# A change to a kernel

A Trainium2 kernel in raw Bass. Each change is traced through the code before it is run; then its result is given, and at the end why.

## The inputs

From the reference program:

~~~python
D_MODEL = 1024
BATCH = 1
SEQ = 256
DEPTH = 2
DEC_BATCH = 1
DEC_SEQ = 512
PAST_LEN = 128
GRID_W = 64
N_MEM = 256
BLOCK = 128
EPS = 1e-6
ROPE_THETA = 10000.0
NEG_INF = -1e30
A_HEADS = 8
A_KV_HEADS = 2
A_HEAD_DIM = 64
A_GROUP = A_HEADS // A_KV_HEADS
A_Q = A_HEADS * A_HEAD_DIM
A_KV = A_KV_HEADS * A_HEAD_DIM
B_HEADS = 8
B_Q_RANK = 384
B_KV_RANK = 256
B_NOPE = 64
B_ROPE = 32
B_V = 64
B_QK = B_NOPE + B_ROPE
C_HEADS = 8
C_KV_HEADS = 2
C_HEAD_DIM = 64
C_GROUP = C_HEADS // C_KV_HEADS
C_WINDOW = 128
C_Q = C_HEADS * C_HEAD_DIM
C_KV = C_KV_HEADS * C_HEAD_DIM
X_HEADS = 4
X_HEAD_DIM = 64
X_Q = X_HEADS * X_HEAD_DIM
N_BRANCH = 4
N_EXPERTS = 16
EC_FACTOR = 2
D_EXPERT = 1024
A_WIDTH = A_Q + 2 * A_KV
B_WIDTH = B_Q_RANK + B_KV_RANK + B_ROPE
C_WIDTH = C_Q + 2 * C_KV
X_WIDTH = X_Q
IN_A = 0
IN_B = IN_A + A_WIDTH
IN_C = IN_B + B_WIDTH
IN_X = IN_C + C_WIDTH
IN_G = IN_X + X_WIDTH
IN_WIDTH = IN_G + N_BRANCH * D_MODEL
BR_A = 0
BR_B = BR_A + A_Q
BR_X = BR_C + C_Q
~~~

The reference program's inputs, by name, type and shape:

~~~text
x_prompt: float32 [1, 256, 1024]
x_sample: float32 [1, 512, 1024]
mem_prompt: float32 [1, 256, 1024]
mem_sample: float32 [1, 256, 1024]
norm1_g: float32 [2, 1024]
w_in: float32 [2, 1024, 6560]
a_q_norm: float32 [2, 64]
a_k_norm: float32 [2, 64]
b_q_a_norm: float32 [2, 384]
b_w_q_b: float32 [2, 384, 768]
b_kv_a_norm: float32 [2, 256]
b_w_kv_b: float32 [2, 256, 1024]
b_q_norm: float32 [2, 96]
b_k_norm: float32 [2, 96]
c_q_norm: float32 [2, 64]
c_k_norm: float32 [2, 64]
c_sink: float32 [2, 8]
x_q_norm: float32 [2, 64]
x_k_norm: float32 [2, 64]
mem_norm_g: float32 [2, 1024]
w_mem_kv: float32 [2, 1024, 512]
w_branch: float32 [2, 1792, 1024]
w_out: float32 [2, 1024, 1024]
norm2_g: float32 [2, 1024]
w_router: float32 [2, 1024, 16]
w_gate_up: float32 [2, 16, 1024, 2048]
w_down: float32 [2, 16, 1024, 1024]
~~~

## The kernel

This version passes the check below. Parts that the changes do not touch are left out, as marked.

~~~python
from contextlib import ExitStack
import concourse.bass as bass
from concourse import mybir
F32 = mybir.dt.float32
F32R = mybir.dt.float32r
U32 = mybir.dt.uint32
ALU = mybir.AluOpType
ACT = mybir.ActivationFunctionType
AX = mybir.AxisListType
P = 128
DEPTH = 2
D = 1024
KD = D // P
SEQS = [(0, 2), (2, 4)]
NT = 6
NTOK = NT * P
# ... lines 17 to 21 left out
NE = 16
# ... lines 23 to 27 left out
SLOT = KD * CW
# ... lines 29 to 40 left out
TILES = (2, 3, 4, 5, 0, 1)
# ... lines 42 to 44 left out
NSAMPLE = 4
# ... lines 46 to 48 left out
class Signal:
    def __init__(self, sem, n, unit=1, lead=LEAD):
        self.sem, self.n, self.unit, self.lead = sem, n, unit, lead
    def start(self, eng):
        if self.lead:
            eng.sem_inc(self.sem, self.lead * self.unit)
    def at(self, layer, k):
        return (layer * self.n + k + 1 + self.lead) * self.unit
class Branch:
    def __init__(self, name, its, heads, rows, unit0, hs0, pair0, prep0, nprep):
# ... lines 59 to 61 left out
        for pair in range(heads // 2):
            for s, (t0, n) in enumerate(SEQS):
# ... lines 64 to 70 left out
    def nkt(self, s):
        return 2 if self.name == "X" else SEQS[s][1]
    def window(self, u):
# ... lines 74 to 76 left out
        t -= SEQS[s][0]
        k0 = max(0, t - 1)
        return k0, min(self.nkt(s), t + 2) - k0
    def key_tile(self, s):
        return 2 * s if self.name == "X" else SEQS[s][0]
# ... lines 82 to 103 left out
def gate_plan(slots):
    cost = [n + 32 for _, _, n in GPARTS for _ in range(3 * KD)]
    steps = [(i, m) for i in range(4) for m in range(3 * KD)]
# ... lines 107 to 113 left out
def gate_slots(name, chunk, chunks):
    per, front = PER[name], FRONT[name] if chunk == 0 else 0
    first, behind = FIRST[name] if chunk == 0 else 0, int(chunk == chunks - 1)
    plan, done = gate_plan(per + front + first + behind)
    def unit(i):
        return i - front if i < front else max(0, i - front - first)
# ... lines 120 to 128 left out
FIRST = {"A": 1, "B": 1, "C": 2, "X": 1}
# ... lines 130 to 138 left out
def build(nc, x_in, mem_in, w, gains, tables, y_prompt, y_sample):
    ctx = ExitStack()
    with ctx:
        def sb(name, shape, dt=F32):
            return ctx.enter_context(nc.sbuf_tensor(name, shape, dt))
# ... lines 144 to 150 left out
        x_acc = nc.dram_tensor("x_acc", [NTOK, D], F32)
        h_rows = nc.dram_tensor("h_rows", [NTOK, D], F32)
        o_rows = nc.dram_tensor("o_rows", [12 * P, NTOK], F32)
        g_cols = nc.dram_tensor("g_cols", [4 * D, NTOK], F32)
# ... lines 155 to 181 left out
        wr = sb("wr", [P, KD, NE])
# ... lines 183 to 207 left out
        rows_region = region("rows_region", 2 * KD * NTOK * 4)
# ... lines 209 to 230 left out
        hT_hi = take("hT_hi", [P, KD, NTOK], F32R)
        hT_lo = take("hT_lo", [P, KD, NTOK], F32R)
        take = rows_region()
        X2 = take("X2", [P, NT, D])
        g_n2 = take("g_n2", [P, D])
        H2 = take("H2", [P, 2, D])
        nscr2 = take("nscr2", [P, D])
        H2T = take("H2T", [P, KD, P])
        affT = take("affT", [NE, NTOK])
        take = rows_region()
        take("before_G", [P, NT, D])
        G = take("G", [P, 2, 4, NTOK])
        take = rows_region()
        XS = take("XS", [CAP, D])
        xsT_hi = take("xsT_hi", [P, KD, CAP], F32R)
        xsT_lo = take("xsT_lo", [P, KD, CAP], F32R)
        sg = take("sg", [CAP, 2, 512])
        act_s = take("act_s", [CAP, DE])
        aT_hi = take("aT_hi", [P, KD, CAP], F32R)
        aT_lo = take("aT_lo", [P, KD, CAP], F32R)
# ... lines 251 to 256 left out
        memT_hi = take("memT_hi", [P, KD, MT * P], F32R)
        memT_lo = take("memT_lo", [P, KD, MT * P], F32R)
# ... lines 259 to 262 left out
        cT = take("cT", [P, 5, NTOK])
        OS = take("OS", [P, NTOK])
        QT = take("QT", [P, 2, NTOK])
        KT = take("KT", [P, 2, NTOK])
# ... lines 267 to 277 left out
        take("before_KC1", [P, 3 * NTOK])
# ... lines 279 to 281 left out
        Q4 = take("Q4", [P, 4, NTOK], F32R)
        junk = take("junk", [P, QR + KVR])
        take("before_VL2", [P, 5 * NTOK - 4 * NTOK - QR - KVR + NTOK])
        VL2 = take("VL2", [P, NT, 2 * HD], F32R)
        OSB = take("OSB", [P, NTOK])
        K2 = take("K2", [P, 2, NTOK], F32R)
# ... lines 288 to 291 left out
        take("before_VLX", [P, 14 * NTOK + 192])
# ... lines 293 to 302 left out
        o_raw0 = take("o_raw0", [P, 4, NTOK])
        o_hi0 = take("o_hi0", [P, 4, NTOK], F32R)
        o_raw1 = take("o_raw1", [P, 4, NTOK])
        oX = take("oX", [P, 2, NTOK])
        o_hi1 = take("o_hi1", [P, 4, NTOK], F32R)
        oX_hi = take("oX_hi", [P, 2, NTOK], F32R)
        mT = take("mT", [P, KD, NTOK])
        gp = take("gp", [P, 2, NTOK])
        take = arena()
        o_lo0 = take("o_lo0", [P, 4, NTOK], F32R)
        take("before_o_lo1", [P, 4, NTOK])
        o_lo1 = take("o_lo1", [P, 4, NTOK], F32R)
        oX_lo = take("oX_lo", [P, 2, NTOK], F32R)
        take("before_mT_lo", [P, 6, NTOK])
        mT_lo = take("mT_lo", [P, KD, NTOK], F32R)
        take = arena()
        mT_hi = take("mT_hi", [P, KD, NTOK], F32R)
        wo_hi0 = take("wo_hi0", [P, 4, 512], F32R)
        wo_hi3a = take("wo_hi3a", [P, 2, 512], F32R)
        take("before_wo_hi1", [P, 2 * NTOK])
# ... lines 323 to 358 left out
        bank = [ctx.enter_context(nc.psum_tensor(f"bank{i}", [P, 512], F32)) for i in range(8)]
# ... lines 360 to 371 left out
        passed = {e: ctx.enter_context(nc.semaphore(f"passed_{e}")) for e in ("act", "pool", "pe", "dve", "sp")}
# ... lines 373 to 442 left out
        mt_hi = sig("mt_hi", KD)
        mt_lo = sig("mt_lo", KD)
# ... lines 445 to 453 left out
        r2_normed = sig("r2_normed", 6)
        x_out = dma_sig("x_out", 6)
        h_out = [dma_sig(f"h_out{i}", 3) for i in range(2)]
# ... lines 457 to 462 left out
        aff_t = sig("aff_t", 2)
        aff_ev = sig("aff_ev", 1)
# ... lines 465 to 471 left out
        xs_t = sig("xs_t", 2 * NE)
        xs_hi = sig("xs_hi", 2 * NE)
# ... lines 474 to 504 left out
        def o_of(br, h, s):
            t0, nt = SEQS[s]
# ... lines 507 to 510 left out
        def o_bank(h, s, rows):
            return bank[5][rows, 0:SEQS[s][1] * P]
# ... lines 513 to 530 left out
        def _(sp):
            def load_w(l, j, src, width, rows=KD):
# ... lines 533 to 552 left out
            for l in range(DEPTH):
# ... lines 554 to 568 left out
                for n in range(3):
                    src = (x_acc if l else x_in)[2 * n * P:2 * (n + 1) * P, :]
# ... lines 571 to 635 left out
                sp.sem_inc(passed["sp"], 1)
# ... lines 637 to 644 left out
                def load_gates(p):
                    sp.dma_start(G[:, p % 2], g_cols[:, :].rearrange("(b q p) n -> p b q n", p=P, q=KD)
# ... lines 647 to 661 left out
                for i in range(2):
                    sp.wait_ge(fg_out[i].sem, fg_out[i].at(l, 2 * NGATE - 1))
                    sp.sem_inc(passed["sp"], 1)
                load_gates(0)
                load_gates(1)
                load_out(0)
                load_out(1)
                sp.wait_ge(s_x0, 16)
                sp.dma_start(X2[:], x_acc[:, :].rearrange("(t p) n -> p t n", p=P)).then_inc(x_in2.sem, 16)
                for p in range(6):
                    sp.wait_ge(br_mm.sem, br_mm.at(l, 8 * p + 7))
                    if p + 2 < MWEIGHTS:
                        load_branch(p + 2)
                    if p == 1:
                        load_o(2)
                    if p == 5:
                        load_out(2)
                        load_out(3)
                    sp.wait_ge(br_ev.sem, br_ev.at(l, 8 * p + 7))
                    load_gates(p + 2)
                sp.wait_ge(br_ev.sem, br_ev.at(l, 63))
                sp.dma_start(g_n2[:], gains["norm2_g"][bass.ds(l, 1), :].to_broadcast([P, D])).then_inc(gn2_in.sem, 16)
                def load_pair_m(ex, i):
                    r, c = i % 2 * 512, i // 2 * DE
                    sp.dma_start(mraw[:, i], kpn(w["w_gate_up"][bass.ds(ex, 1), r:r + 512, c:c + DE]))\
                      .then_inc(m_in_pair[i].sem, 16)
                def load_down(ex, i):
                    r, c = i // 2 * 512, i % 2 * 512
                    sp.dma_start(m_raw(8 + i), kpn(w["w_down"][bass.ds(ex, 1), r:r + 512, c:c + 512]))\
                      .then_inc(m_in_down[i].sem, 16)
                def m_loads(e):
                    for pos in range(4, MPOS):
                        ex = sp.snap(l * NE + e + 1)
                        sp.wait_ge(m_used.sem, m_used.at(l, e * MPOS + pos))
                        if pos < 8:
                            load_pair_m(ex, m_pair(pos))
                        else:
                            load_down(ex, pos - 8)
                for i, t in enumerate(TILES):
                    if i == NT - 1:
                        sp.wait_ge(out_mm.sem, out_mm.at(l, 11))
                        for n in range(3):
# ... lines 704 to 710 stand in the diff
                    load_down(l * NE, i)
                with sp.Fori(0, NE - 1) as e:
                    m_loads(e)
            sp.wait_ge(y_done.sem, y_done.at(DEPTH - 1, NE - 1))
            sp.dma_start(y_prompt, x_acc[0:2 * P, :]).then_inc(s_out, 16)
            sp.dma_start(y_sample, x_acc[2 * P:NTOK, :]).then_inc(s_out, 16)
            sp.wait_ge(s_out, 32)
        @block.gpsimd
        def _(pool):
            start_signals(pool, 0)
            pool.memset(ones[:], 1.0)
            pool.memset(eps_t[:], EPS)
            pool.drain()
            pool.affine_select(out=ident[:], in_=ones[:], compare_op=ALU.is_equal, fill=0.0, base=0,
                               pattern=[[-1, P]], channel_multiplier=1).then_inc(s_cst, 1)
            pool.wait_ge(xin_in[4].sem, (LEAD + 1) * 16)
            pool.dma_start(x_acc[:, :], x_in).then_inc(s_x0, 16)
            for t, src in ((cosB, "cosB"), (sinB, "sinB"), (ndist, "ndist"), (slopes, "slopes")):
                pool.dma_start(t[:], tables[src]).then_inc(s_tab, 16)
            def norm_p(l, br, it):
                nu = len(br.units)
                for u, (h, s, t, last) in enumerate(br.units):
                    pool.wait_ge(p_rec.sem, p_rec.at(l, br.unit0 + it * nu + u))
                    pool.sem_inc(passed["pool"], 1)
                    n = br.window(u)[1] * P
                    pool.tensor_scalar(PR[:, u % 3, 0:n], PR[:, u % 3, 0:n], prec[:, u % 4:u % 4 + 1], 1.0,
                                       ALU.mult, ALU.mult).then_inc(p_norm.sem, 1)
            for l in range(DEPTH):
                for name in "ABC":
                    for it in range(BR[name].its):
                        norm_p(l, BR[name], it)
                norm_p(l, BR["X"], 0)
                for i in [*range(16), 16, 18, 20, 22]:
                    c = i % 8
                    pool.wait_ge(br_ev.sem, br_ev.at(l, 17 + 2 * i))
                    pool.tensor_tensor(mT[:, c, :], mT[:, c, :], gp[:, i % 2, :], ALU.add).then_inc(acc_made.sem, 1)
                def gather(e, col):
                    pool.tensor_copy(ig[:], idxT[:, bass.ds(col, 1)]).then_inc(ig_ok.sem, 1)
                    pool.wait_ge(ig_ok.sem, ig_ok.at(l, e - 1))
                    pool.sem_inc(passed["pool"], 1)
                    pool.indirect_dma_start(XS[:], None, h_rows[:, :], bass.IndirectOffsetOnAxis(ap=ig[:], axis=0))\
                        .then_inc(xs_in.sem, 16)
# ... lines 753 to 760 stand in the diff
                    .then_inc(xs_in.sem, 16)
                pool.tensor_copy(isc[:], idxT[:, 0:1]).then_inc(first_sent.sem, 1)
                def expert(e, first, last):
                    if not last:
                        col = 1 if first else pool.snap(e + 1)
                        pool.wait_ge(xs_t.sem, xs_t.at(l, 2 * e + 1))
                        pool.sem_inc(passed["pool"], 1)
                        gather(e + 1, col)
                    if not first:
                        pool.wait_ge(y_out.sem, y_out.at(l, e - 1))
                        pool.sem_inc(y_done.sem, 1)
                    col = e if first or last else pool.snap(e)
# ... lines 773 to 778 stand in the diff
                                            compute_op=ALU.add).then_inc(y_out.sem, 16)
                    if last:
                        pool.wait_ge(y_out.sem, y_out.at(l, e))
                        pool.sem_inc(y_done.sem, 1)
                expert(0, True, False)
                with pool.Fori(1, NE - 1) as e:
                    expert(e, False, False)
                expert(NE - 1, False, True)
        @block.scalar
        def _(act):
            def hi_gemm(l, slot, k, used, last_use):
                act.wait_ge(w_in_slot[slot].sem, w_in_slot[slot].at(l, k))
                act.wait_ge(used.sem, used.at(l, last_use))
                act.activation(whi[:, slot, :], wraw[:, slot, :], ACT.Copy).then_inc(hi_made.sem, 1)
            def hi_quarter(l, i, slot, k, used, last_use, part):
                if i == 0:
                    act.wait_ge(w_in_slot[slot].sem, w_in_slot[slot].at(l, k))
                    act.sem_inc(passed["act"], 1)
                    act.wait_ge(used.sem, used.at(l, last_use))
                c = slice(i * 512, (i + 1) * 512)
                act.activation(whi[:, slot, c], wraw[:, slot, c], ACT.Copy).then_inc(hi_part.sem, 1)
            def gate_copy(l, g, i):
                n = GPARTS[i][2]
                act.wait_ge(fg_mm.sem, fg_mm.at(l, 4 * g + i))
                act.wait_ge(fg_out[i % 2].sem, fg_out[i % 2].at(l, 2 * g + i // 2 - 1))
                act.activation(fgs[:, i % 2, 0:n], gate_banks[i % 2][:, 0:n], ACT.Copy).then_inc(fg_ev.sem, 1)
            def hi_moe(l, e, pos):
                loaded = m_in_pair[m_pair(pos)] if pos < 8 else m_in_down[pos - 8]
                act.wait_ge(loaded.sem, loaded.at(l, e))
                act.wait_ge(m_used.sem, m_used.at(l, e * MPOS + pos - WSLOTS))
                act.activation(m_hi(pos), m_raw(pos), ACT.Copy).then_inc(hi_made.sem, 1)
            def row_squares(l, n):
                act.wait_ge(xin_in[n].sem, xin_in[n].at(l, 0))
                act.sem_inc(passed["act"], 1)
                for i in (2 * n, 2 * n + 1):
                    act.activation(xin[:, MT, :] if l and n < 2 else nscr[:], xin[:, i, :], ACT.Square,
                                   accum_out=row_ss[:, i:i + 1])
                    act.drain()
            def row_roots(l, n):
                i = slice(2 * n, 2 * n + 2)
                act.activation(row_rt[:, i], row_ss[:, i], ACT.Sqrt, bias=eps_t[:, 0:1], scale=1.0 / D).then_inc(row_root.sem, 1)
            def mem_copy(l, g):
                c = g // MT
                act.wait_ge(mem_mm.sem, mem_mm.at(l, g))
                act.activation(mkv[:, g % MT, c * CW:(c + 1) * CW], bank[4 + (g + 2) % 4][:, 0:CW], ACT.Copy)\
                   .then_inc(mem_ev.sem, 1)
            def row_high(l, i):
                act.wait_ge(row_turned.sem, row_turned.at(l, i))
                to, c = row_turned_to(i, True)
                for h in range(2):
                    ins = act.activation(to[:, 4 * h:4 * h + 4, c],
                                         row_bank(i, h)[:].rearrange("p (k n) -> p k n", k=4), ACT.Copy)
                ins.then_inc(row_hi.sem, 1)
            def z_copy(l, j, t):
# ... lines 833 to 835 left out
                if j < 5:
                    act.activation(Z[:, j - 2, t, :], b[:, 0:256], ACT.Copy).then_inc(z_ev.sem, 1)
                elif j < 7:
                    act.activation(ZB[:, t, (j - 5) * 256:(j - 4) * 256], b[:, 0:256], ACT.Copy).then_inc(z_ev.sem, 1)
                else:
                    act.activation(ZB[:, t, 512:640], b[:, 0:128], ACT.Copy)
                    act.activation(krope[:, t, :], b[:, 128:160], ACT.Copy).then_inc(z_ev.sem, 1)
# ... lines 843 to 853 left out
            def prep_copies(l, k0, parts):
                for i, (dst, rows, cols) in enumerate(parts):
                    act.wait_ge(prep_t.sem, prep_t.at(l, k0 + i))
                    act.activation(dst, prep_banks[i % 3][0:rows, 0:cols], ACT.Copy)\
# ... lines 858 to 880 left out
            def out_half(l, br, it, u):
# ... lines 882 to 886 left out
                act.activation(o_of(br, h, s), o_bank(h, s, slice(HD, P)), ACT.Copy).then_inc(o_half.sem, 1)
            def v_high(l, br, it):
                act.activation(v_parts(br)[:][..., 0:HD], v_raw(br, it), ACT.Copy).then_inc(v_hi.sem, 1)
            def o_high(l, b, k):
                if b < 3:
                    act.wait_ge(o_in[b].sem, o_in[b].at(l, 0))
                    act.sem_inc(passed["act"], 1)
                raw, hi, _ = o_parts(b)
                act.activation(hi[:, k, :], raw[:, k, :], ACT.Copy).then_inc(oc_hi.sem, 1)
            def merge_high(l, u):
                if u in (13, 15, 17, 19):
                    i = (u - 13) // 2
                    if i == 0:
                        act.wait_ge(mw_in[0].sem, mw_in[0].at(l, 0))
                        act.sem_inc(passed["act"], 1)
                        act.wait_ge(fg_mm.sem, fg_mm.at(l, 4 * 14 + 3))
                    raw, hi, _ = m_weight(0)
                    act.activation(hi[:, i, :], raw[:, i, :], ACT.Copy).then_inc(mw_hi.sem, 1)
                if u in (14, 16, 18, 20):
                    o_high(l, 0, (u - 14) // 2)
            def attend(l, br, it, halves):
# ... lines 908 to 933 left out
                for u, (h, s, t, last) in enumerate(br.units):
# ... lines 935 to 939 left out
                    t0, _ = SEQS[s]
# ... lines 941 to 943 left out
                    act.activation(PH[:, k0:k0 + n, (t - t0) * P:(t - t0 + 1) * P],
                                   bank[3 + u % 2][:, 0:n * P].rearrange("p (k n) -> p k n", k=n), ACT.Copy)\
# ... lines 946 to 967 left out
            def turned_ac(l, br, it):
                k0 = it * br.nprep + br.prep0
                prep_copies(l, k0, [(K2[:, 0, c:c + n], P, n) for c, n in ((0, 512), (512, 256))])
                for i in range(2, 6):
# ... lines 972 to 974 left out
                    act.activation(Q4[0:HD, 2 * j, c:c + n], b[0:HD, 0:n], ACT.Copy)
                    act.activation(Q4[HD:P, 2 * j + 1, c:c + n], b[HD:P, 0:n], ACT.Copy).then_inc(prep_ev.sem, 1)
# ... lines 977 to 979 left out
            for l in range(DEPTH):
# ... lines 981 to 1031 left out
                for i2 in range(br.its // 2):
                    for sub in range(2):
                        it = i2 * 2 + sub
                        hi_gemm(l, 1, it + 6, fg_mm, it * 4 + 15)
                        for t in range(NT):
# ... lines 1037 to 1039 left out
                            act.activation(QS[:, t * 2 * BQK:(t + 1) * 2 * BQK], b[:, 0:2 * BQK], ACT.Copy)
                            act.activation(KS[:, t * 2 * BQK:(t + 1) * 2 * BQK].rearrange("p (h c) -> p h c", h=2)[:, :, 0:HD],
                                           kv[:, :, 0:HD], ACT.Copy)
                            act.activation(VS[:, t, :].rearrange("p (h c) -> p h c", h=2), kv[:, :, HD:2 * HD], ACT.Copy)\
# ... lines 1044 to 1048 left out
                        for t in range(NT):
                            act.wait_ge(z_mm.sem, z_mm.at(l, it * NT + (ZX * NT + t)))
                            act.sem_inc(passed["act"], 1)
                            act.activation(Z[:, it, t, :], bank[3 + t % 3][:, 0:256], ACT.Copy)\
# ... lines 1053 to 1070 left out
                def weight_high(w, used):
                    act.wait_ge(mw_in[w % 2].sem, mw_in[w % 2].at(l, w // 2))
                    act.sem_inc(passed["act"], 1)
                    act.wait_ge(used.sem, used.at(l, 4 * 15 + 3 if w == 1 else 8 * (w - 2) + 7))
                    raw, hi, _ = m_weight(w)
                    act.activation(hi, raw, ACT.Copy).then_inc(mw_hi.sem, 1)
                def out_high(q):
                    act.wait_ge(wo_in[q].sem, wo_in[q].at(l, 0))
                    act.sem_inc(passed["act"], 1)
                    act.wait_ge(br_mm.sem, br_mm.at(l, 31 if q < 2 else 47))
                    if q < 2:
                        ins = act.activation((wo_hi0, wo_hi1)[q][:], wo_raw(q), ACT.Copy)
                    else:
                        for h in range(2):
                            ins = act.activation(((wo_hi2a, wo_hi2b), (wo_hi3a, wo_hi3b))[q - 2][h][:],
                                                 wo_raw(q)[:, 2 * h:2 * h + 2, :], ACT.Copy)
                    ins.then_inc(wo_hi_made.sem, 1)
                def merged_high(c):
# ... lines 1089 to 1092 left out
                    act.sem_inc(passed["act"], 1)
                    act.activation(mT_hi[:, c, :], mT[:, c, :], ACT.Copy).then_inc(mt_hi.sem, 1)
# ... lines 1095 to 1098 left out
                    if p + 1 < MWEIGHTS:
                        weight_high(p + 1, br_mm if p else fg_mm)
                    if p in (0, 2):
                        for k in range(4):
                            o_high(l, (1, None, 2)[p], k)
                    if p == 1:
                        for k in range(2):
                            o_high(l, 3, k)
                    if p == 4:
                        out_high(0)
                        out_high(1)
                    if p == 6:
                        merged_high(0)
                        merged_high(1)
                out_high(2)
                merged_high(2)
                merged_high(3)
                out_high(3)
                for c in range(4, KD):
                    merged_high(c)
                def mean_square(i):
                    act.wait_ge(out_ev.sem, out_ev.at(l, 2 * i + 1))
                    act.activation(nscr2[:], X2[:, TILES[i], :], ACT.Square, accum_out=row_ss[:, i % 2:i % 2 + 1])
                    act.drain()
                    act.activation(row_rt[:, i % 2:i % 2 + 1], row_ss[:, i % 2:i % 2 + 1], ACT.Sqrt, bias=eps_t[:, 0:1],
                                   scale=1.0 / D).then_inc(r2_root.sem, 1)
                def turned_high(t, h):
                    act.wait_ge(rl_mm.sem, rl_mm.at(l, t - 1))
                    act.wait_ge(r2_turn.sem, r2_turn.at(l, 2 * t + h))
                    act.activation(H2T[:, 4 * h:4 * h + 4, :], bank[4 + h][:].rearrange("p (k n) -> p k n", k=4),
                                   ACT.Copy).then_inc(r2_ev.sem, 1)
                mean_square(0)
                for t in range(NT):
                    turned_high(t, 0)
                    if t == NT - 1:
                        mean_square(t)
                    turned_high(t, 1)
                    if t == NT - 1:
                        act.preload_act_table(ACT.Exp)
                    act.wait_ge(rl_max.sem, rl_max.at(l, t))
                    act.activation(lg[:, t, :], bank[6][:, 0:NE], ACT.Exp, bias=rst[:, t, 3:4], scale=row_rt[:, t % 2:t % 2 + 1],
# ... lines 1140 to 1152 stand in the diff
                    act.wait_ge(turned.sem, turned.at(l, k))
                    act.activation(dst, bank[b][:, 0:4 * CAP].rearrange("p (k n) -> p k n", k=4), ACT.Copy)\
                       .then_inc(done.sem, 1)
                for h in range(2):
                    part_copies(l, xs_t, h, 7 - h, xsT_hi[:, 4 * h:4 * h + 4, :], xs_hi)
                def next_mem(pos):
                    if pos in (7, 8):
                        row_squares(l + 1, pos - 7)
                    if pos == 8:
                        row_roots(l + 1, 0)
                        row_roots(l + 1, 1)
                    if pos == 9:
                        hi_gemm(l + 1, 0, 0, m_used, -WSLOTS)
                    if pos == 10:
                        row_high(l + 1, 0)
                        row_high(l + 1, 1)
                def expert(e, last):
                    for pos in range(MPOS):
                        if pos + AHEAD < MPOS:
                            hi_moe(l, e, pos + AHEAD)
                        elif not last:
                            hi_moe(l, e + 1, pos + AHEAD - MPOS)
                        if pos in (1, 5):
                            i = pos // 4
                            act.wait_ge(m_used.sem, m_used.at(l, MPOS * e + 4 * i + 1))
                            act.wait_ge(act_ok.sem, act_ok.at(l, 2 * e + i - 2))
                            act.activation(sg[:, i, :], bank[2 * i][0:CAP, :], ACT.Silu).then_inc(silu_ok.sem, 1)
                        if pos in (5, 8):
                            i = pos // 8
                            part_copies(l, a_t, 2 * e + i, 6, aT_hi[:, 4 * i:4 * i + 4, :], a_hi)
                        if pos in (7, 9) and not last:
                            i = pos // 9
                            part_copies(l, xs_t, 2 * e + 2 + i, 7, xsT_hi[:, 4 * i:4 * i + 4, :], xs_hi)
                        if pos in (10, 11):
                            i = pos - 10
                            ex = act.snap(e) if not last else e
                            act.wait_ge(y_done.sem, y_done.at(l, e - 1))
                            act.sem_inc(passed["act"], 1)
                            act.wait_ge(m_used.sem, m_used.at(l, MPOS * e + pos))
                            act.sem_inc(passed["act"], 1)
                            gate = valT[:, bass.ds(ex, 1)] if not last else valT[:, ex:ex + 1]
                            act.activation(YS[:, i * 512:(i + 1) * 512], bank[4 + i][0:CAP, :], ACT.Copy, scale=gate)\
# ... lines 1195 to 1202 left out
        def _(dve):
# ... lines 1204 to 1383 left out
            def attend(l, br, it, quarters):
# ... lines 1385 to 1394 left out
                def biased(u):
# ... lines 1396 to 1400 left out
                    o = (3 - (t - SEQS[s][0]) + k0) * P
# ... lines 1402 to 1422 left out
                def low(u):
                    h, s, t, last = br.units[u]
                    k0, n = br.window(u)
                    c = slice((t - SEQS[s][0]) * P, (t - SEQS[s][0] + 1) * P)
# ... lines 1427 to 1484 left out
            for l in range(DEPTH):
# ... lines 1486 to 1597 left out
                for c in range(6, KD):
# ... lines 1599 to 1601 left out
                def residual(g):
                    i, c = g // 2, g % 2
                    cols = slice(c * 512, (c + 1) * 512)
                    dve.wait_ge(out_mm.sem, out_mm.at(l, OUT_AT[g]))
                    x = X2[:, TILES[i], cols]
                    dve.tensor_tensor(x, x, bank[g % 4][:], ALU.add).then_inc(out_ev.sem, 1)
                    if i >= 2:
                        dve.wait_ge(h_out[i % 2].sem, h_out[i % 2].at(l, i // 2 - 1))
                    dve.wait_ge(out_ev.sem, out_ev.at(l, g))
                    dve.tensor_tensor(H2[:, i % 2, cols], x, g_n2[:, cols], ALU.mult).then_inc(xg_made.sem, 1)
                def inverse_root(i):
                    dve.wait_ge(r2_root.sem, r2_root.at(l, i))
                    dve.reciprocal(row_rt[:, i % 2:i % 2 + 1], row_rt[:, i % 2:i % 2 + 1]).then_inc(r2_inv.sem, 1)
                def affinity(i):
                    dve.wait_ge(rl_mm.sem, rl_mm.at(l, i))
                    dve.tensor_reduce(rst[:, i, 0:1], bank[6][:, 0:NE], AX.X, ALU.max, negate=True)
                    dve.drain()
                    dve.wait_ge(r2_inv.sem, r2_inv.at(l, i))
                    dve.tensor_tensor(rst[:, i, 3:4], rst[:, i, 0:1], row_rt[:, i % 2:i % 2 + 1], ALU.mult).then_inc(rl_max.sem, 1)
                    dve.wait_ge(rl_exp.sem, rl_exp.at(l, i))
                    dve.reciprocal(rst[:, i, 2:3], rst[:, i, 1:2])
                    dve.drain()
                    dve.tensor_scalar(lg[:, i, :], lg[:, i, :], rst[:, i, 2:3], None, ALU.mult).then_inc(rl_aff.sem, 1)
                def affinities_in(s):
                    t0, n = SEQS[s]
                    dve.wait_ge(aff_t.sem, aff_t.at(l, 1 - s))
                    dve.tensor_copy(affT[:, t0 * P:(t0 + n) * P], bank[6 + s][0:NE, 512 - n * P:512])
                    dve.drain()
                def best8(s, r):
                    t0, n = SEQS[s]
                    a = affT[:, t0 * P:(t0 + n) * P]
                    c = s * CAPS[0] + 8 * r
                    v = val[:, c:c + 8]
                    dve.max(v, a)
                    dve.drain()
                    dve.max_index(idu[:, c:c + 8], v, a)
                    if r + 1 < CAPS[s] // 8:
                        dve.match_replace(a, v, a, -1.0)
                    dve.drain()
                dve.wait_ge(x_in2.sem, x_in2.at(l, 0))
                dve.wait_ge(gn2_in.sem, gn2_in.at(l, 0))
# ... lines 1643 to 1670 stand in the diff
                dve.wait_ge(top_t.sem, top_t.at(l, 0))
                dve.tensor_copy(valT[:], bank[4][0:CAP, 0:NE])
                dve.tensor_copy(idxT[:], bank[5][0:CAP, 0:NE])
                dve.drain().then_inc(top_ev.sem, 1)
                def low_parts(hi_done, k, b, dst, hi, done):
                    dve.wait_ge(hi_done.sem, hi_done.at(l, k))
                    dve.tensor_tensor(dst, bank[b][:, 0:4 * CAP].rearrange("p (k n) -> p k n", k=4), hi, ALU.subtract)\
                       .then_inc(done.sem, 1)
                dve.wait_ge(first_sent.sem, first_sent.at(l, 0))
                lo_moe(l, 0, 0)
                lo_moe(l, 0, 1)
                for h in range(2):
                    k = slice(4 * h, 4 * h + 4)
                    low_parts(xs_hi, h, 7 - h, xsT_lo[:, k, :], xsT_hi[:, k, :], xs_lo)
                lo_moe(l, 0, 2)
                def expert(e, last):
                    for pos in range(MPOS):
                        nxt = pos + AHEAD
                        if nxt < MPOS:
                            lo_moe(l, e, nxt)
                        elif not last:
                            lo_moe(l, e + 1, nxt - MPOS)
                        if pos in (3, 7):
                            i = pos // 4
                            dve.wait_ge(m_used.sem, m_used.at(l, MPOS * e + 4 * i + 3))
                            dve.wait_ge(silu_ok.sem, silu_ok.at(l, 2 * e + i))
                            dve.tensor_tensor(act_s[:, i * 512:(i + 1) * 512], sg[:, i, :], bank[2 * i + 1][0:CAP, :],
                                              ALU.mult).then_inc(act_ok.sem, 1)
                        if pos in (5, 8):
                            k = slice(pos // 8 * 4, pos // 8 * 4 + 4)
                            low_parts(a_hi, 2 * e + pos // 8, 6, aT_lo[:, k, :], aT_hi[:, k, :], a_lo)
                        if pos in (7, 9) and not last:
                            k = slice(pos // 9 * 4, pos // 9 * 4 + 4)
                            low_parts(xs_hi, 2 * e + 2 + pos // 9, 7, xsT_lo[:, k, :], xsT_hi[:, k, :], xs_lo)
                        if last and l + 1 < DEPTH and pos in (8, 9):
                            row_norms(l + 1, pos - 8)
                        if last and l + 1 < DEPTH and pos == 10:
                            lo_mem(l + 1)
                with dve.Fori(0, NE - 1) as e:
                    expert(e, False)
                expert(NE - 1, True)
        @block.tensor
        def _(pe):
            def product3(out, lhs_hi, lhs_lo, rhs_hi, rhs_lo, first, last):
                pe.matmul(out, lhs_hi, rhs_hi, start=first, stop=False)
                pe.matmul(out, lhs_hi, rhs_lo, start=False, stop=False)
                return pe.matmul(out, lhs_lo, rhs_hi, start=False, stop=last)
            def row_turn(l, i):
                pe.wait_ge(row_normed.sem, row_normed.at(l, i))
                pe.wait_ge(row_lo.sem, row_lo.at(l, i - 2))
                for k in range(KD):
# ... lines 1722 to 1724 left out
            def group3(out, t, slot, width, hi=hT_hi, lo=hT_lo):
                wh = whi[:, slot, 0:KD * width].rearrange("p (k n) -> p k n", k=KD)
                wl = wlo[:, slot, 0:KD * width].rearrange("p (k n) -> p k n", k=KD)
                c = slice(t * P, (t + 1) * P)
                for k in range(KD):
                    ins = product3(out, hi[:, k, c], lo[:, k, c], wh[:, k, :], wl[:, k, :], k == 0, k == KD - 1)
# ... lines 1731 to 1749 left out
            def gate_part(l, g, i, m, j):
# ... lines 1751 to 1759 left out
                ins = pe.matmul(gate_banks[i % 2][:, 0:n], lhs, rhs, start=m == 0, stop=m == 3 * KD - 1)
                if m == 3 * KD - 1:
                    ins.then_inc(fg_mm.sem, 1)
            def attend(l, br, it, j0):
# ... lines 1764 to 1787 left out
                def output(u):
# ... lines 1789 to 1793 left out
                    nq = SEQS[s][1] * P
# ... lines 1795 to 1840 left out
            for l in range(DEPTH):
# ... lines 1842 to 1873 left out
                pe.sem_inc(passed["pe"], 1)
# ... lines 1875 to 1907 left out
                for p in range(MSTEPS):
# ... lines 1909 to 1914 left out
                    for i in range(4):
                        c = slice((i if b < 3 else 4 * (p % 2) + i) * P, (i + 1 if b < 3 else 4 * (p % 2) + i + 1) * P)
                        for h, (t0, n) in enumerate(((256, 512), (0, 256))):
                            q = 8 * p + 2 * i + h
                            pe.wait_ge(br_ev.sem, br_ev.at(l, q - 8))
                            if q == 5:
                                pe.wait_ge(o_ev.sem, o_ev.at(l, 55))
                                pe.sem_inc(passed["pe"], 1)
                            if q == 6:
                                pe.wait_ge(fg_ev.sem, fg_ev.at(l, 4 * NGATE - 1))
                                pe.sem_inc(passed["pe"], 1)
# ... lines 1926 to 1929 left out
                def project(g, k0, k1):
                    i, c = g // 2, g % 2
                    if k0 == 0:
                        if i < 2:
                            pe.wait_ge(wo_lo_made.sem, wo_lo_made.at(l, 2 * c + 1))
                        pe.wait_ge(out_ev.sem, out_ev.at(l, g - 4))
                        pe.wait_ge(br_ev.sem, br_ev.at(l, 56 + g if g < 4 else 63))
                    t = slice(TILES[i] * P, (TILES[i] + 1) * P)
                    for k in range(k0, k1):
                        if g in (0, 2):
                            pe.wait_ge(mt_lo.sem, mt_lo.at(l, k))
                        ins = product3(bank[g % 4][:], mT_hi[:, k, t], mT_lo[:, k, t], wo_hi(2 * c + k // 4, k % 4),
                                       wo_lo(2 * c + k // 4)[:, k % 4, :], k == 0, k == KD - 1)
                    if k1 == KD:
                        ins.then_inc(out_mm.sem, 1)
                def turn_h(i, halves=(0, 1)):
                    for h in halves:
                        pe.wait_ge(xg_made.sem, xg_made.at(l, 2 * i + h))
                        pe.wait_ge(r2_ev.sem, r2_ev.at(l, 2 * (i - 1) + h))
                        for k in range(4):
                            kk = 4 * h + k
                            ins = pe.transpose(bank[4 + h][:, k * P:(k + 1) * P], H2[:, i % 2, kk * P:(kk + 1) * P], ident[:])
                        ins.then_inc(r2_turn.sem, 1)
                def route(i, halves=(0, 1)):
                    pe.wait_ge(rl_exp.sem, rl_exp.at(l, i - 1))
                    for h in halves:
                        pe.wait_ge(r2_ev.sem, r2_ev.at(l, 2 * i + h))
                        for k in range(4 * h, 4 * h + 4):
                            ins = pe.matmul(bank[6][:, 0:NE], H2T[:, k, :], wr[:, k, :], start=k == 0, stop=k == KD - 1)
                    if 1 in halves:
                        ins.then_inc(rl_mm.sem, 1)
                def turn_affinities(s):
                    i0, n = (NSAMPLE, NT - NSAMPLE) if s == 0 else (0, NSAMPLE)
                    pe.wait_ge(rl_aff.sem, rl_aff.at(l, i0 + n - 1))
                    pe.sem_inc(passed["pe"], 1)
                    for i in range(n):
                        c = 512 - (n - i) * P
                        ins = pe.transpose(bank[6 + s][0:NE, c:c + P], lg[:, i0 + i, :], ident[:])
                    ins.then_inc(aff_t.sem, 1)
                pe.wait_ge(g2_in.sem, g2_in.at(l, 1))
                for k0 in (0, 4):
                    for g in (0, 2):
                        project(g, k0, k0 + 4)
                project(1, 0, KD)
                project(3, 0, 4)
                turn_h(0)
                project(3, 4, KD)
                for i in range(2, NT):
                    project(2 * i, 0, 4)
                    if i == 2:
                        route(0)
                    project(2 * i, 4, KD)
                    turn_h(i - 1)
                    project(2 * i + 1, 0, 4)
# ... lines 1984 to 1992 stand in the diff
                turn_affinities(0)
                pe.wait_ge(top_done.sem, top_done.at(l, 0))
                pe.sem_inc(passed["pe"], 1)
                pe.transpose(bank[4][0:CAP, 0:NE], val[:], ident[0:NE, 0:NE])
                pe.transpose(bank[5][0:CAP, 0:NE], idf[:], ident[0:NE, 0:NE]).then_inc(top_t.sem, 1)
                def turn_part(src, h, b, done):
                    for k in range(4):
                        kk = 4 * h + k
                        ins = pe.transpose(bank[b][:, k * CAP:(k + 1) * CAP], src[:, kk * P:(kk + 1) * P], ident[0:CAP, 0:CAP])
                    ins.then_inc(done.sem, 1)
                def turn_xs(e, h):
                    pe.wait_ge(xs_in.sem, xs_in.at(l, e))
                    pe.wait_ge(xs_lo.sem, xs_lo.at(l, 2 * e + (h - 1)))
                    turn_part(XS, h, 7, xs_t)
                for h in range(2):
                    pe.wait_ge(xs_in.sem, xs_in.at(l, 0))
                    turn_part(XS, h, 7 - h, xs_t)
                def expert(e, last):
                    pe.wait_ge(xs_lo.sem, xs_lo.at(l, 2 * e + 1))
                    for pos in range(MPOS):
                        pe.wait_ge(lo_made.sem, lo_made.at(l, m_lo_index(e, pos)))
                        wh, wl = m_hi(pos), m_lo(pos)
                        if pos < 8:
                            if pos % 4 == 0:
                                pe.wait_ge(act_ok.sem, act_ok.at(l, 2 * e + (pos // 4 - 2)))
                            out, hi, lo, half = bank[pos // 2][0:CAP, :], xsT_hi, xsT_lo, pos % 2
                        else:
                            i, half = (pos - 8) % 2, (pos - 8) // 2
                            if i == 0:
                                pe.wait_ge(a_lo.sem, a_lo.at(l, 2 * e + half))
                            if half == 0:
                                pe.wait_ge(y_ev.sem, y_ev.at(l, 2 * e + (i - 2)))
                            out, hi, lo = bank[4 + i][0:CAP, :], aT_hi, aT_lo
                        for k in range(4):
                            kk = half * 4 + k
                            ins = product3(out, hi[:, kk, :], lo[:, kk, :], wh[:, k, :], wl[:, k, :],
                                           half == 0 and k == 0, half == 1 and k == 3)
                        ins.then_inc(m_used.sem, 1)
                        if pos in (5, 8):
                            i = pos // 8
# ... lines 2033 to 2046 left out
def shape_tables():
# ... lines 2048 to 2055 left out
    pos = np.concatenate([np.arange(n * P) for _, n in SEQS])
# ... lines 2057 to 2067 left out
def kernel(**inputs):
# ... lines 2069 to 2074 left out
    def give(name, a):
        a = _np.ascontiguousarray(a)
        arrays[f"in_{name}_dram"] = a
        return nc.dram_tensor(f"in_{name}_dram", a.shape, _mybir.dt.from_np(a.dtype), kind="ExternalInput").ap()
# ... lines 2079 to 2085 left out
    outs = [nc.dram_tensor(f"out_{i}_dram", (1, n * P, D), _mybir.dt.float32, kind="ExternalOutput").ap()
            for i, (_, n) in enumerate(SEQS)]
# ... lines 2088 to 2090 left out
~~~

## The check

Each version is built for the chip and then run in the instruction-level simulator with its race detector on. The run must end, and the outputs must be finite and agree with the reference within bounds. A version can fail by a data race, a semaphore race, a deadlock, NaN or inf, wrong values, a read of memory that it has not written, or a refusal by the build. The simulator fills memory that was never written with NaN and refuses most reads of bytes that still belong to an earlier tile.

## Change 1, to the kernel above

~~~diff
--- before.py
+++ after.py
@@ -704,7 +704,8 @@
                             load_pair_m(l * NE, n)
                     sp.wait_ge(r2_normed.sem, r2_normed.at(l, i))
                     sp.dma_start(x_acc[t * P:(t + 1) * P, :], X2[:, t, :]).then_inc(x_out.sem, 16)
-                    sp.dma_start(h_rows[t * P:(t + 1) * P, :], H2[:, i % 2, :]).then_inc(h_out[i % 2].sem, 16)
+                    if i < NT - 1:
+                        sp.dma_start(h_rows[t * P:(t + 1) * P, :], H2[:, i % 2, :]).then_inc(h_out[i % 2].sem, 16)
                 sp.wait_ge(xs_in.sem, xs_in.at(l, 0))
                 load_pair_m(l * NE, 3)
                 for i in range(4):
@@ -753,8 +754,6 @@
                 for i in range(2):
                     pool.wait_ge(h_out[i].sem, h_out[i].at(l, 2))
                     pool.sem_inc(passed["pool"], 1)
-                pool.wait_ge(x_out.sem, x_out.at(l, 5))
-                pool.sem_inc(passed["pool"], 1)
                 pool.wait_ge(top_ev.sem, top_ev.at(l, 0))
                 pool.sem_inc(passed["pool"], 1)
                 pool.indirect_dma_start(XS[:], None, h_rows[:, :], bass.IndirectOffsetOnAxis(ap=idxT[:, 0:1], axis=0))\
@@ -773,6 +772,9 @@
                     pool.tensor_copy(isc[:], idxT[:, bass.ds(col, 1)]).then_inc(isc_ok.sem, 1)
                     pool.wait_ge(isc_ok.sem, isc_ok.at(l, e))
                     pool.sem_inc(passed["pool"], 1)
+                    if first:
+                        pool.wait_ge(x_out.sem, x_out.at(l, 5))
+                        pool.sem_inc(passed["pool"], 1)
                     pool.wait_ge(y_ev.sem, y_ev.at(l, 2 * e + 1))
                     pool.sem_inc(passed["pool"], 1)
                     pool.indirect_dma_start(x_acc[:, :], bass.IndirectOffsetOnAxis(ap=isc[:], axis=0), YS[:], None,
@@ -1140,13 +1142,17 @@
                                    accum_out=rst[:, t, 1:2]).then_inc(rl_exp.sem, 1)
                     act.activation(H2[:, t % 2, :], H2[:, t % 2, :], ACT.Copy, scale=row_rt[:, t % 2:t % 2 + 1])\
                        .then_inc(r2_normed.sem, 1)
+                    if t == NT - 1:
+                        act.wait_ge(r2_normed.sem, r2_normed.at(l, t))
+                        act.dma_start(h_rows[TILES[t] * P:(TILES[t] + 1) * P, :], H2[:, t % 2, :])\
+                           .then_inc(h_out[t % 2].sem, 16)
+                    if t == NSAMPLE - 1:
+                        act.wait_ge(aff_t.sem, aff_t.at(l, 0))
+                        act.activation(affT[:, SEQS[1][0] * P:NTOK], bank[7][0:NE, :], ACT.Copy).then_inc(aff_ev.sem, 1)
                     if t + 1 < NT:
                         act.preload_act_table(ACT.Sqrt)
                     if t + 2 < NT:
                         mean_square(t + 1)
-                    if t == NSAMPLE - 1:
-                        act.wait_ge(aff_t.sem, aff_t.at(l, 0))
-                        act.activation(affT[:, SEQS[1][0] * P:NTOK], bank[7][0:NE, :], ACT.Copy).then_inc(aff_ev.sem, 1)
                 for pos in range(AHEAD):
                     hi_moe(l, 0, pos)
                 def part_copies(l, turned, k, b, dst, done):
@@ -1643,28 +1649,31 @@
                 for i in range(NT):
                     if i == 2:
                         affinity(0)
+                    if i == NSAMPLE + 1:
+                        best8(1, 1)
                     if i >= 1:
                         inverse_root(i - 1)
                     if i == NSAMPLE + 1:
-                        dve.wait_ge(aff_ev.sem, aff_ev.at(l, 0))
-                        best8(1, 0)
-                        best8(1, 1)
+                        best8(1, 2)
                     residual(2 * i)
                     if i == NSAMPLE + 1:
-                        best8(1, 2)
                         best8(1, 3)
                     if i >= 2:
                         affinity(i - 1)
+                    if i == NSAMPLE:
+                        dve.wait_ge(aff_ev.sem, aff_ev.at(l, 0))
+                        best8(1, 0)
+                    if i == NSAMPLE + 1:
+                        best8(1, 4)
                     residual(2 * i + 1)
-                best8(1, 4)
+                best8(1, 5)
                 inverse_root(NT - 1)
-                best8(1, 5)
+                best8(1, 6)
+                best8(1, 7)
                 affinity(NT - 1)
-                best8(1, 6)
                 affinities_in(0)
                 for r in range(CAPS[0] // 8):
                     best8(0, r)
-                best8(1, 7)
                 dve.tensor_copy(idf[:, 0:CAPS[0]], idu[:, 0:CAPS[0]])
                 dve.tensor_scalar(idf[:, CAPS[0]:CAP], idu[:, CAPS[0]:CAP], float(SEQS[1][0] * P), None, ALU.add)
                 dve.drain().then_inc(top_done.sem, 1)
@@ -1984,9 +1993,12 @@
                     route(i - 1)
                     if i == NT - 1:
                         turn_h(i, (0,))
-                    project(2 * i + 1, 4, KD)
                     if i == NSAMPLE:
+                        project(2 * i + 1, 4, 6)
                         turn_affinities(1)
+                        project(2 * i + 1, 6, KD)
+                    else:
+                        project(2 * i + 1, 4, KD)
                 route(NT - 1, (0,))
                 turn_h(NT - 1, (1,))
                 route(NT - 1, (1,))
~~~

### Trace

1. Diff, in order.
 - SP: the `h_rows` store of the last tile (i = 5, t = 1, slot 1, `h_out[1]`) is skipped. The `x_acc` store of `X2[:, t, :]` stays.
 - Pool: the wait `x_out.at(l, 5)` and its `passed` increment leave the place before the first gather into `XS`.
 - Pool: both reappear in `expert` under `if first`, before the scatter-add into `x_acc`.
 - ACT: at t = 5 it waits for its own `r2_normed`, then issues the `h_rows` store of tile 1 from `H2[:, 1, :]`, incrementing `h_out[1]` by 16.
 - ACT: the copy of bank 7 to `affT` columns 256 to 767 moves ahead of the Sqrt preload and `mean_square(4)`.
 - DVE: the `best8(1, r)` rounds and the `aff_ev` wait are moved.
 - PE: `turn_affinities(1)` now sits between k 0-5 and k 6-7 of `project(9)`.

2. Could the moved store break the `h_out[1]` count? Increments per layer are i = 1 and i = 3 from SP, and i = 5 from ACT. DVE `residual(10)` waits `h_out[1].at(l, 1)` before rewriting slot 1. ACT's scale of that slot follows `xg_made`, PE's turns and the later chain, and only then does ACT issue the third store. The third increment is therefore issued after the first two have landed. Pool still waits `h_out[i].at(l, 2)` for both. The explicit `r2_normed` wait closes ACT's own write-to-DMA hazard on `H2`. ACT is an HWDGE issuer, and the plain fp32 copy has no cast, so the operand is legal.

3. Could the PE, DVE and ACT moves deadlock around i = 4? PE has issued project(8), turn_h(3), project(9, 0, 4) and route(3), then k 4 and 5. It waits for `rl_aff.at(l, 3)`. DVE reaches `affinity(3)` after residual(8), and that needs rl_mm(3), rl_exp(3) and r2_inv(3). ACT t = 3 produces rl_exp from route(3), and none of these needs project(9) finished. PE then transposes into bank 7 and raises `aff_t` to its first count. ACT copies bank 7 and raises `aff_ev`. DVE passes, runs best8(1, 0), then residual(9) once PE ends project(9). ACT's `mean_square(4)` needs residual(9), and it now stands behind the copy. The wait chain closes with no cycle.

4. Does the interleaved turn disturb accumulation? project(9) accumulates in bank 9 % 4 = 1, and turn_affinities(1) writes bank 7. A clear of bits in bank 7 leaves bank 1's bits alone, as the Trainium skill page "PSUM — Partial Sum Buffer" states that the zero region is one bank. The group keeps start at k = 0 and stop at k = 7.

5. Are all rounds of the sample selection still run in order? i = 4 gives round 0. i = 5 gives rounds 1, 2, 3 and 4. After the loop come 5, then 6 and 7. That is 8 rounds, 64 columns, matching 512 * 2 / 16. Each ends in a drain, and `idf` is copied after all of them. `affinities_in(0)` writes columns 0 to 255 of `affT`, which sequence 1 does not use. The order of rounds is intact.

6. The removed wait: what did `x_out.at(l, 5)` protect besides `x_acc`? `take = rows_region()` restarts the same region for `X2` and for `XS`. `before_G` has X2's shape and is used to step over it, which agrees with that reading. Bytes per partition:
 - `X2`: 6 * 4096 = 24576, bytes 0 to 24575. Tile 0 is 0-4095, and tile 1 is 4096-8191.
 - CAP = 32 + 64 = 96. `XS`: 0-4095. `xsT_hi`: 8 * 96 * 4 = 3072, bytes 4096-7167. `xsT_lo`: 7168-10239.
 So the gather lands on X2 tile 0, and `xsT_hi` lands on X2 tile 1.

7. Tile 0 leaves at i = 4 on SP: `x_acc` store, then the `h_rows` store, then `h_out[0]`. Is the read of tile 0 over before the gather? Pool waits `h_out[0].at(l, 2)`, the later DMA of the same queue. The skill page "DMA: Bandwidth & Descriptors" says that within a queue of one SDMA engine, a later descriptor's completion means the earlier one has finished reading. Both have 128 partitions, so the chip may keep this pair apart, but no semaphore states it. This pair stays doubtful rather than certain.

8. Tile 1 leaves at i = 5, the last trip: SP waits `r2_normed.at(l, 5)` and issues the `x_acc` store reading `X2[:, 1, :]`, signalled only on `x_out`. No later `h_rows` store exists on SP any more, since the new one goes through ACT. So even the read-order argument of step 7 is missing here. Who waits for `x_out`?
 - Pool, in `expert(0, True, False)`, only before the scatter.
 - The gather before it waits for `h_out[0]`, `h_out[1]` and `top_ev`.

9. Follow the write onto tile 1. Gather raises `xs_in`. PE waits `xs_in.at(l, 0)` and transposes `XS` to banks 7 and 6, raising `xs_t`. ACT's `part_copies(l, xs_t, h, 7 - h, xsT_hi[...], xs_hi)` waits `xs_t`, then writes bytes 4096 upward. Could ACT's `hi_moe` waits order it? Those wait for `m_in_pair[...]` and `m_used`, semaphores of weight DMAs, and no printed one includes `x_out`. `top_ev` comes from DVE through PE transposes, also without `x_out`. SP's own `wait_ge(xs_in...)` follows the issue of the store, not its completion. Issue and completion differ, so the DMA read of `X2[:, 1, :]` and ACT's write of `xsT_hi` overlap in 4096-7167 with nothing printed between them.

10. Does the reinserted wait come early enough? It stands after the `isc` copy in expert 0, while both part copies belong to the work before expert 0. It protects the `x_acc` DRAM rows against the scatter, but not the SBUF bytes. In time the store may usually finish during the top-k work, so the values may come out right, but a detector judging ordering sees an unordered read and write in each layer.

11. Weighing: the selection, the PSUM move and the `h_out` count hold. The fault met first is the reused row region: possibly the gather on tile 0, and more firmly ACT's `xsT_hi` write on tile 1, against SP's `x_acc` stores. The forecast is a data race report; hidden waits inside left-out lines are the remaining doubt.

Verdict before the run: it fails with a data race (chance of passing: 10 in 100).

### Result

The version failed with a data race.

~~~text
RaceCondition: Single-core race (core 0)
WRITE(xsT_hi_73) without proper synchronization with prior op READ(X2_64) that updates x_out to 352, but this WRITE only waited on x_out >= 336. The prior op is SDMA packets on HWDGE queue of SP (qSPDynamicHW) engines 0,1,2,3,4,5,6,7,8,9,10,11,12,13,14,15 (#170 on engine 0).
Prior Instruction I-488 :  SP DMACopy wait:S[r2_normed]>=22 out=[dt.float32@x_acc_set+131072:[[1024, 128], [1, 1024]]] in=[dt.float32@X2_64_set+1024:[[6144, 128], [1, 1024]]] queue=qSPDynamicHW mode=Copy oob_is_err=True cce_op=AluOpType.bypass single_packet=False ant_dge_precooked=True  update:S[x_out]+=16
Current Instruction I-4519 : ACT Activation wait:S[xs_t]>=17 out=[dt.float32r@xsT_hi_73_set:[[768, 128], [1, 384]]] in=[dt.float32@bank7_set:[[512, 128], [1, 384]], 0, 1, 0] func=ActivationFunctionType.Copy  update:S[xs_hi]++1
~~~

## Trying a fix

Steps 8 to 10 found it: the prior READ is SP's last `x_acc` store of layer 0, from `X2[:, 1, :]`, raising `x_out` to 352; the WRITE is ACT's first `xsT_hi` copy, ordered only after 336. The Pool wait moved into `expert` no longer precedes it. A wait for `x_out.at(l, 5)` on ACT before the copies closes the gap and leaves the first gather early.

~~~diff
--- before.py
+++ after.py
@@ -1160,4 +1160,6 @@
                     act.activation(dst, bank[b][:, 0:4 * CAP].rearrange("p (k n) -> p k n", k=4), ACT.Copy)\
                        .then_inc(done.sem, 1)
+                act.wait_ge(x_out.sem, x_out.at(l, 5))
+                act.sem_inc(passed["act"], 1)
                 for h in range(2):
                     part_copies(l, xs_t, h, 7 - h, xsT_hi[:, 4 * h:4 * h + 4, :], xs_hi)
~~~

The full count puts every X2 store before `xsT_hi`, and DVE's `xsT_lo`, which also reaches tile 1, follows `xs_hi`. The last store needs only `r2_normed`, which ACT has already raised, so no cycle arises; next-layer increments need later ACT work. The gather touches tile 0 only, and the known 336 suggests that read is ordered. The extra `passed` increment likely has no counted reader. A hidden overlap in left-out lines is the main risk. Chance of passing: 84 in 100.

The patched version passed the check.

The run confirms that ACT's wait for the sixth `x_out` count orders the last store before both `xsT_hi` copies; the patched version was not run on a chip. The patch cures the fault. ACT's copies, and DVE's `xsT_lo` behind them, now wait for that store, while the first gather still does not. The run did not test the added `passed["act"]` increment alone, and that it has no counted reader was a guess at left-out lines.

## Why change 1 failed

What decides is that the SBUF bytes that a DMA reads may not be overwritten by a compute instruction until the DMA's reads are known to be done. The full count of its own semaphore shows that, and so can the full count of a later DMA whose packets follow in the same rings. For the last `x_acc` store, ACT's first copy was ordered behind neither. The DMA skill page ties the full completion increment to the DMA having finished. Before the change, Pool waited for all six stores ahead of the first gather, so `xs_in`, PE's transposes and `xs_t` carried that order to ACT. A chip has the same unordered read, so a late store could put transposed rows into `x_acc`.

The trace in hindsight. Steps 6, 8 and 9 decided it: the shared row region, the missing `x_out` wait and the `xsT_hi` write on tile 1. Step 9 wrongly counts `m_used` among the semaphores of weight DMAs: PE's matmuls raise it, in `ins.then_inc(m_used.sem, 1)`. Its reservation about unprinted waits is settled by the message.

Step 7's doubt about the gather on tile 0 was not reported, and the patched version passes with that gather still free of any `x_out` wait. Within one ring a later packet's write comes after an earlier packet's read. Both stores of i = 4 cover 128 partitions on SP's queue, so the full `h_out[0]` count shows that tile 0 has been read, and step 7 is wrong that no semaphore states it. The credit of `x_out >= 336` likely comes from there.

The selection, PSUM and `h_out` conclusions of steps 2 to 5 agree with the patched version, which keeps those edits.

To carry over. When a wait on a DMA's completion is moved later, list every buffer that shares bytes with the DMA's SBUF source, and check that each writer which the wait had ordered, on any engine, is still ordered behind that DMA's reads, not only the users of its DRAM destination.
